# A change to a kernel

A Trainium2 kernel in raw Bass. Each change is traced through the code before it is run; then its result is given, and at the end why.

## The inputs

From the reference program:

~~~python
D_MODEL = 1024
BATCH = 1
SEQ = 512
DEPTH = 1
DEC_BATCH = 8
DEC_SEQ = 16
PAST_LEN = 512
CHUNK = 64
N_MEM = 256
EPS = 1e-6
GDN_HEADS = 4
GDN_DK = 128
GDN_DV = 128
GDN_CONV = 4
GDN_QK = GDN_HEADS * GDN_DK
GDN_V = GDN_HEADS * GDN_DV
GDN_CONV_DIM = 2 * GDN_QK + GDN_V
SC_DIM = 256
SC_GROUPS = 4
SC_CONV = 3
SB_HEADS = 4
SB_DH = 64
SB_W = SB_HEADS * SB_DH
SB_BLOCK = 128
D_MIX = GDN_V + SC_DIM + SB_W
IN_SIZES = (GDN_QK, GDN_QK, GDN_V, GDN_V, GDN_HEADS, GDN_HEADS,
            SC_DIM, SC_DIM, SC_DIM, SB_W, SB_W, SB_W)
D_IN = 2 * GDN_QK + 2 * GDN_V + 2 * GDN_HEADS + 3 * SC_DIM + 3 * SB_W
MEM_HEADS = 4
MEM_DH = 128
MEM_W = MEM_HEADS * MEM_DH
D_FF = 2816
FFN_CONV = 3
kernel_name = "hybrid_streaming_encoder_step"
F32 = jnp.float32
~~~

The reference program's inputs, by name, type and shape:

~~~text
x_prompt: float32 [1, 512, 1024]
x_sample: float32 [8, 16, 1024]
mem_prompt: float32 [1, 256, 1024]
state_gdn: float32 [1, 8, 4, 128, 128]
cache_gdn_conv: float32 [1, 8, 3, 1536]
cache_sc_conv: float32 [1, 8, 2, 256]
cache_sb_k: float32 [1, 8, 512, 4, 64]
cache_sb_v: float32 [1, 8, 512, 4, 64]
cache_mem_k: float32 [1, 8, 256, 4, 128]
cache_mem_v: float32 [1, 8, 256, 4, 128]
cache_ffn_conv: float32 [1, 8, 2, 2816]
norm_mix_g: float32 [1, 1024]
w_in: float32 [1, 1024, 3592]
gdn_conv_w: float32 [1, 4, 1536]
gdn_A_log: float32 [1, 4]
gdn_dt_bias: float32 [1, 4]
gdn_norm_g: float32 [1, 128]
sc_conv_w: float32 [1, 3, 256]
sc_norm_g: float32 [1, 256]
sb_norm_g: float32 [1, 256]
w_mix_out: float32 [1, 1024, 1024]
norm_mem_g: float32 [1, 1024]
mem_in_norm_g: float32 [1, 1024]
w_mq: float32 [1, 1024, 512]
w_mk: float32 [1, 1024, 512]
w_mv: float32 [1, 1024, 512]
mq_norm_g: float32 [1, 128]
mk_norm_g: float32 [1, 128]
w_mo: float32 [1, 512, 1024]
norm_ffn_g: float32 [1, 1024]
w_gate: float32 [1, 1024, 2816]
w_up: float32 [1, 1024, 2816]
ffn_conv_w: float32 [1, 3, 2816]
w_down: float32 [1, 2816, 1024]
~~~

## The kernel

This version passes the check below. Parts that the changes do not touch are left out, as marked.

~~~python
import concourse.bass as bass
from concourse import mybir
from contextlib import ExitStack
F32 = mybir.dt.float32
F32R = mybir.dt.float32r
ALU = mybir.AluOpType
ACT = mybir.ActivationFunctionType
AX = mybir.AxisListType
P = 128
D_MODEL, SEQ, DEC_BATCH, DEC_SEQ, PAST_LEN = 1024, 512, 8, 16, 512
KD = D_MODEL // P
TOK = SEQ + DEC_BATCH * DEC_SEQ
PT = SEQ // P
NT = TOK // P
# ... lines 15 to 18 left out
SC_DIM, SB_W, SB_DH = 256, 256, 64
D_IN = 3592
D_FF = 2816
FT = D_FF // P
GAB = 2048
SCOL = GAB + 2 * HEADS
CKCOL = SCOL + 3 * SC_DIM + SB_W
# ... lines 26 to 28 left out
BLK = 2048
# ... lines 30 to 35 left out
R2 = R1 + 2 * KD * TOK * 4
R3 = R2 + 6 * BLK * 4
R5 = R3 + FT * TOK * 4
def hybrid_step(nc, A, O):
    ctx = ExitStack()
    with ctx:
# ... lines 42 to 56 left out
        mhi = at("mhi", [P, KD, N_MEM], R0, F32R)
        mlo = at("mlo", [P, KD, N_MEM], R0 + KD * N_MEM * 4, F32R)
# ... lines 59 to 62 left out
        hhi = at("hhi", [P, KD, TOK], R1, F32R)
        hlo = at("hlo", [P, KD, TOK], R1 + KD * TOK * 4, F32R)
# ... lines 65 to 80 left out
        mxhi = at("mxhi", [P, KD, TOK], R3 + 4 * TOK * 4, F32R)
        mxlo = at("mxlo", [P, KD, TOK], R1, F32R)
# ... lines 83 to 87 left out
        wraw = [at(f"wraw{n}", [P, BLK], R2 + BLK * 4 * n) for n in range(2)]
        whi = [at(f"whi{n}", [P, BLK], R2 + BLK * 4 * (2 + n), F32R) for n in range(2)]
        wlo = [at(f"wlo{n}", [P, BLK], R2 + BLK * 4 * (4 + n), F32R) for n in range(2)]
# ... lines 91 to 111 left out
        act = at("act", [P, FT, TOK], R3)
# ... lines 113 to 133 left out
        w8raw = keep("w8raw", [P, KD, 8])
        w8hi = keep("w8hi", [P, KD, 8], F32R)
        w8lo = keep("w8lo", [P, KD, 8], F32R)
# ... lines 137 to 158 left out
        scst = keep("scst", [P, 2, 18])
        qbl = at("qbl", [P, 2, DEC_BATCH, 32], R0 + 15456)
        fcw = at("fcw", [P, FT, 3], R5)
        cacheF = at("cacheF", [P, FT, 16], R5 + 288)
        fcst = at("fcst", [P, FT, 18], R5 + 1696)
        strow = at("strow", [27, GDN_DIM], R1 + 24576)
        scsrow = at("scsrow", [18, SC_DIM], R1 + 24576 + 6144)
        frow = at("frow", [16, D_FF], R5 + 3296)
        fsrow = at("fsrow", [18, D_FF], R5 + 3296)
        assert at_r5[0] <= 229344, at_r5[0]
        assert R5 + 3296 + D_FF * 4 <= R5 + 15360
        bank = [ctx.enter_context(nc.psum_tensor(f"bank{b}", [P, 512], F32)) for b in range(8)]
        bank_full = [sem(f"bank_full{b}") for b in range(8)]
        bank_free = [sem(f"bank_free{b}") for b in range(8)]
        w_loaded = [sem(f"w_loaded{n}") for n in range(2)]
        s = {n: sem(n) for n in (
            "eps_ready", "ident_ready", "consts", "small_loaded", "gmin_loaded", "gmix_loaded", *[f"x_loaded{n}" for n in range(XIN)], "rstd_ready", "xn_ready", "h_hi_ready",
            "w_hi_ready", "w_lo_ready", "w8_ready", "kstep", "conv_done", "sig_ready", "silu_done", "sq_ready", "rinv_ready",
            "l2_done", "gates", "gates_act", "rhs_ready", "dif_ready", "dt_ready", "dtu_ready", "small_exp",
            "lt_ready", "xt0_ready", "lm_ready", "kd_ready", "vc_loaded0", "vc_loaded1", "vc_loaded2", "vc_loaded3",
            *[f"kc_loaded{n}" for n in range(DEC_BATCH)], "A_ready", "q_blocks", "st_loaded", "vm_ready", "sqf_ready", "rf_ready", "y_ready",
            "yhi_ready", "ylo_ready", "xres_loaded", "gm_loaded", "f_loaded", "qsq_ready", "qr_ready", "qm_ready",
            "max_ready", "prob_ready", *[f"mc_loaded{n}" for n in range(DEC_BATCH)], "om_hi", "ffn_conv", "ffn_silu", "ahi_ready",
            "alo_ready", "out_sb", "out_mk", "out_mv", "out_rows", "out_frows", "out_pstate", "out_sstate",
            "out_y", "dve_chain", "act_chain", "pool_chain")}
        def flat(t):
            return t[:, :, :].rearrange("p a b -> p (a b)")
        def quad(b):
            return bank[b][:, :].rearrange("p (a b) -> p a b", a=4)
        def conv_s(t):
            return t[:, PAD + SEQ:PAD + SEQ + DEC_BATCH * (PAD + DEC_SEQ)].rearrange("p (b t) -> p b t", b=DEC_BATCH)
        def tri(i):
            return uptri if i < PT else up16
        def mixed(f):
            return qkvz[:, f, :] if f < 4 else yb[:, f - 4, :] if f < 6 else yc[:, f - 6, :]
        def dest1(n, mem, x):
            return mem[:, :, n * P:(n + 1) * P] if n < 2 else x[:, :, (n - 2) * P:(n - 1) * P]
        def at_banks(n):
            return 1 if SB_ITEMS[n][0] == "p" else 2
        turns = [0] * 8
        use = {}
        ring_at = [0, 0]
        ksteps = [0]
        ends = {}
        def filled(eng, key):
            b, n = use[key]
            eng.wait_ge(bank_full[b], n)
            return b
        def evacuated(eng, key):
            b, n = use[key]
            eng.wait_ge(bank_free[b], n)
        def passed(eng, key):
            kind, what = ends[key]
            if kind == "bank":
                filled(eng, what)
            else:
                eng.wait_ge(s["kstep"], what)
        blocks = []
        def cols(w, c0, n=256):
            blocks.append((w[:, c0:c0 + n].rearrange("(k p) c -> p k c", p=P), KD, n))
            return len(blocks) - 1
        def rows(w, k0, nk, c0):
            blocks.append((w[k0 * P:(k0 + nk) * P, c0:c0 + 512].rearrange("(k p) c -> p k c", p=P), nk, 512))
            return len(blocks) - 1
        B_MK = [rows(A["w_mk"], k, 4, 0) for k in (0, 4)]
        B_MV = [rows(A["w_mv"], k, 4, 0) for k in (0, 4)]
        B_CQ = cols(A["w_in"], SCOL + 3 * SC_DIM)
        B_CK = [rows(A["w_in"], k, 4, CKCOL) for k in (0, 4)]
        B_SB, B_SC, B_SX = [cols(A["w_in"], SCOL + SC_DIM * n) for n in range(3)]
        B_QKV = [cols(A["w_in"], 256 * n) for n in range(6)]
        B_Z = [cols(A["w_in"], 256 * n) for n in (6, 7)]
        B_OUT = [[rows(A["w_mix_out"], k, 4, 512 * h) for k in (4, 0)] for h in range(2)]
        B_MQ = [cols(A["w_mq"], 256 * n) for n in range(2)]
        B_MO = [[rows(A["w_mo"], 0, 4, 512 * h)] for h in range(2)]
        B_GU = [(cols(A["w_gate"], 256 * n), cols(A["w_up"], 256 * n)) for n in range(FT // 2)]
        B_DN = [[rows(A["w_down"], k, min(4, FT - k), 512 * h) for k in range(0, FT, 4)] for h in range(2)]
        NB = len(blocks)
        def wv(t, i):
            _, nk, n = blocks[i]
            return t[i % 2][:, 0:nk * n].rearrange("p (k c) -> p k c", k=nk)
# ... lines 239 to 254 left out
        WOVEN = [(name, i, c) for name, i in [("sC", B_SC), ("sx", B_SX)] + [(("qkv", n), b) for n, b in enumerate(B_QKV)]
# ... lines 256 to 260 left out
        def _(pe):
            T = nc.tensor
            def take(key, long=False):
                if long:
                    b = RING + ring_at[1] % 2
                    ring_at[1] += 1
                else:
                    b = ring_at[0] % RING
                    ring_at[0] += 1
                turns[b] += 1
                use[key] = (b, turns[b])
                if turns[b] > 1:
                    pe.wait_ge(bank_free[b], turns[b] - 1)
                return b
            def done(ins, key):
                ins.then_inc(bank_full[use[key][0]], 1)
            def step(ins, key):
                ins.then_inc(s["kstep"], 1)
                ksteps[0] += 1
                ends[key] = ("k", ksteps[0])
            def across(name, i, hi, lo, cs=(0, 1)):
                pe.wait_ge(s["w_lo_ready"], i + 1)
                wh, wl = wv(whi, i), wv(wlo, i)
                for c in cs:
                    keys = [(name, c, h) for h in range(2)]
                    bs = [take(k) for k in keys]
                    for k in range(KD):
                        for w, parts in ((wh, (hi, lo)), (wl, (hi,))):
                            for h in range(2):
                                for a in parts:
                                    ins = T.matmul(bank[bs[h]][:, 0:HALF], w[:, k, c * P:(c + 1) * P],
                                                   a[:, k, h * HALF:(h + 1) * HALF],
                                                   start=(k == 0 and w is wh and a is hi),
                                                   stop=(k == KD - 1 and w is wl))
                                if k == KD - 1 and w is wl:
                                    done(ins, keys[h])
                ends[i] = ("bank", keys[1])
            def across_half(name, i, h):
                pe.wait_ge(s["w_lo_ready"], i + 1)
                wh, wl = wv(whi, i), wv(wlo, i)
                hs = slice(h * HALF, (h + 1) * HALF)
                for c in range(2):
                    b = take((name, c, h))
                    for k in range(KD):
                        cs = slice(c * P, (c + 1) * P)
                        o = bank[b][:, 0:HALF]
                        T.matmul(o, wh[:, k, cs], hhi[:, k, hs], start=(k == 0), stop=False)
                        T.matmul(o, wh[:, k, cs], hlo[:, k, hs], start=False, stop=False)
                        ins = T.matmul(o, wl[:, k, cs], hhi[:, k, hs], start=False, stop=(k == KD - 1))
                    done(ins, (name, c, h))
                if h == 1:
                    ends[i] = ("bank", (name, 1, 1))
            def down(name, half, blks, left, tiles, ready=None, behind=lambda i: None):
                keys = [(name, half, t) for t in range(tiles)]
                bs = [take(k) for k in keys]
                nk = sum(blocks[i][1] for i in blks)
                k = 0
                for i in blks:
                    pe.wait_ge(s["w_lo_ready"], i + 1)
                    wh, wl = wv(whi, i), wv(wlo, i)
                    for kk in range(blocks[i][1]):
                        if ready:
                            ready(half, k)
                        hi, lo = left(half, k)
                        for t in range(tiles):
                            o = bank[bs[t]][:, :]
                            T.matmul(o, hi[:, t * P:(t + 1) * P], wh[:, kk, :], start=(k == 0), stop=False)
                            T.matmul(o, hi[:, t * P:(t + 1) * P], wl[:, kk, :], start=False, stop=False)
                            ins = T.matmul(o, lo[:, t * P:(t + 1) * P], wh[:, kk, :], start=False, stop=(k == nk - 1))
                            if k == nk - 1:
                                done(ins, keys[t])
                        if k < nk - 1:
                            step(ins, (name, half, k))
                        else:
                            ends[(name, half, k)] = ("bank", keys[-1])
                        k += 1
                    ends[i] = ends[(name, half, k - 1)]
                    behind(i)
            def rows_tile(name, half, blks, left, t):
                b = take((name, half, t))
                k, tt = 0, slice(t * P, (t + 1) * P)
                nk = sum(blocks[i][1] for i in blks)
                for i in blks:
                    if t == 0:
                        pe.wait_ge(s["w_lo_ready"], i + 1)
                    wh, wl = wv(whi, i), wv(wlo, i)
                    for kk in range(blocks[i][1]):
                        hi, lo = left(half, k)
                        T.matmul(bank[b][:, :], hi[:, tt], wh[:, kk, :], start=(k == 0), stop=False)
                        T.matmul(bank[b][:, :], hi[:, tt], wl[:, kk, :], start=False, stop=False)
                        ins = T.matmul(bank[b][:, :], lo[:, tt], wh[:, kk, :], start=False, stop=(k == nk - 1))
                        k += 1
                    if t == NT - 1 and k < nk:
                        step(ins, i)
                done(ins, (name, half, t))
                if t == NT - 1:
                    ends[blks[-1]] = ("bank", (name, half, t))
            def turn_rows(kind, n, src, ready):
                pe.wait_ge(s["xn_ready"], ready)
                for g in range(2):
                    b = take((kind, n, g))
                    for j in range(4):
                        ins = T.transpose(bank[b][:, j * P:(j + 1) * P], src[:, (4 * g + j) * P:(4 * g + j + 1) * P],
# ... lines 364 to 481 left out
            pe.wait_ge(s["w8_ready"], 2)
            for h in range(2):
                b = take(("gates", h))
                hs = slice(h * HALF, (h + 1) * HALF)
                for k in range(KD):
                    T.matmul(bank[b][0:8, 0:HALF], w8hi[:, k, :], hhi[:, k, hs], start=(k == 0), stop=False)
                    T.matmul(bank[b][0:8, 0:HALF], w8hi[:, k, :], hlo[:, k, hs], start=False, stop=False)
                    ins = T.matmul(bank[b][0:8, 0:HALF], w8lo[:, k, :], hhi[:, k, hs], start=False, stop=(k == KD - 1))
                done(ins, ("gates", h))
            down("ck", 0, B_CK, lambda h, k: (hhi[:, k, :], hlo[:, k, :]), NT)
# ... lines 492 to 497 left out
            across("sB", B_SB, hhi, hlo)
# ... lines 499 to 519 left out
            def squares(c):
                pe.wait_ge(s["sq_ready"], c + 1)
# ... lines 522 to 525 left out
            for j in range(4):
                across(("z", j // 2), B_Z[j // 2], hhi, hlo, (j % 2,))
# ... lines 528 to 535 left out
            pe.wait_ge(s["conv_done"], 14)
# ... lines 537 to 721 left out
            down("out", 0, B_OUT[0], left_y, NT, ready_y)
            for n in range(NT):
                rows_tile("out", 1, B_OUT[1], left_y, n)
# ... lines 725 to 826 left out
            for bt in range(DEC_BATCH):
# ... lines 828 to 839 left out
                for half in range(2):
                    b2 = take(("mo", half, n)) if kk == 0 else use[("mo", half, n)][0]
                    wh, wl = wv(whi, B_MO[half][0]), wv(wlo, B_MO[half][0])
# ... lines 843 to 855 left out
            for j in range(FT):
                ins = T.transpose(bank[b][:, 16 * j:16 * j + 16], frow[:, j * P:(j + 1) * P], ident[0:16, 0:16])
# ... lines 858 to 861 left out
            across_half(("gate", 0), B_GU[0][0], 0)
            turn_norm3(4)
            across_half(("up", 0), B_GU[0][1], 0)
# ... lines 865 to 867 left out
            across_half(("gate", 0), B_GU[0][0], 1)
            across_half(("up", 0), B_GU[0][1], 1)
            for j in range(1, FT // 2):
                across(("gate", j), B_GU[j][0], hhi, hlo)
                across(("up", j), B_GU[j][1], hhi, hlo)
            def ready_a(h, k):
                pe.wait_ge(s["alo_ready"], FT * h + k + 1)
            def left_a(h, k):
                n = (FT * h + k) % KD
                return hhi[:, n, :], hlo[:, n, :]
            down("dn", 0, B_DN[0], left_a, NT, ready_a)
            pe.wait_ge(s["ffn_conv"], FT)
            for g in range(6):
                b = take(("frow", g))
                for j in range(4 * g, min(FT, 4 * g + 4)):
                    ins = T.transpose(bank[b][0:18, (j % 4) * P:(j % 4 + 1) * P], fcst[:, j, :], ident[:, :])
                done(ins, ("frow", g))
            down("dn", 1, B_DN[1], left_a, NT, ready_a)
        @block.sync
        def _(sp):
            D = sp.dma_start
            def load_w(i):
                if i >= 2:
                    sp.wait_ge(s["w_lo_ready"], i - 1)
                D(wv(wraw, i), blocks[i][0]).then_inc(w_loaded[i % 2], 16)
            def load_rows(n):
                if n >= XIN:
                    sp.wait_ge(s["xn_ready"], n - XIN + 1)
                src = A["mem_prompt"][n * P:(n + 1) * P, :] if n < 2 else \
                    A["x_prompt"][(n - 2) * P:(n - 1) * P, :] if n < 2 + PT else A["x_sample"]
                D(xin[n % XIN][:, :], src).then_inc(s[f"x_loaded{n % XIN}"], 16)
            load_w(0)
            load_rows(0)
            D(gmin[:, :], A["mem_in_norm_g"].partition_broadcast(P)).then_inc(s["gmin_loaded"], 16)
            load_rows(1)
            load_rows(2)
            D(gmix[:, :], A["norm_mix_g"].partition_broadcast(P)).then_inc(s["gmix_loaded"], 16)
            load_w(1)
            load_rows(3)
            load_rows(4)
            load_w(2)
# ... lines 909 to 915 left out
            for i in range(3, B_OUT[0][0]):
                load_w(i)
                if i == B_CK[0]:
                    for t in range(2):
                        evacuated(sp, ("mk", 0, t))
                    D(O["p_mem_k"].rearrange("(t p) c -> p t c", p=P), mkout[:, :, :]).then_inc(s["out_mk"], 16)
                    for t in range(2):
                        evacuated(sp, ("mv", 0, t))
                    D(O["p_mem_v"].rearrange("(t p) c -> p t c", p=P), memv[:, :, :]).then_inc(s["out_mv"], 16)
                if i == B_QKV[1]:
                    for t in range(NT):
                        evacuated(sp, ("ck", 0, t))
                    for col, name in ((0, "sb_k"), (256, "sb_v")):
                        D(O["p_" + name].rearrange("(t p) c -> p t c", p=P), ckv[:, 0:PT, col:col + 256])\
                            .then_inc(s["out_sb"], 16)
                        D(O["s_" + name], ckv[:, PT, col:col + 256]).then_inc(s["out_sb"], 16)
            def load_k(bt):
                D(kraw[bt][:, :, :], A["cache_sb_k"][bt].rearrange("(j p) c -> p j c", p=P))\
                    .then_inc(s[f"kc_loaded{bt}"], 16)
            def load_v(bt):
                D(vraw[bt % 4][:, :, :], A["cache_sb_v"][bt].rearrange("(j p) c -> p j c", p=P))\
                    .then_inc(s[f"vc_loaded{bt % 4}"], 16)
            for bt in range(4):
                sp.wait_ge(s["w_lo_ready"], B_Z[bt // 2] + 1)
                load_k(bt)
            for c in range(2):
                for h in range(2):
                    filled(sp, (("z", 1), c, h))
            for bt in range(4, DEC_BATCH):
                load_k(bt)
            load_v(0)
            load_v(1)
            for g in range(4):
                evacuated(sp, ("strow", g))
            D(O["p_gdn_conv"], strow[0:3, :]).then_inc(s["out_rows"], 16)
            D(O["s_gdn_conv"], strow[3:27, :]).then_inc(s["out_rows"], 16)
            D(O["p_sc_conv"], scsrow[0:2, :]).then_inc(s["out_rows"], 16)
            D(O["s_sc_conv"], scsrow[2:18, :]).then_inc(s["out_rows"], 16)
            sp.wait_ge(s["out_rows"], 64)
            load_v(2)
            load_v(3)
            for n in range(2):
                filled(sp, ("kc", 2 * n + 1, 1))
                load_w(B_OUT[0][n])
            for x in (0, 1):
                passed(sp, ("av", N_P + x))
                for b2 in range(2):
                    load_v(4 + 2 * x + b2)
            evacuated(sp, ("dX", LEVELS - 1, PT - 1))
            evacuated(sp, ("dX", SAMPLE_LEVELS - 1, PT))
            for bt in range(DEC_BATCH):
                D(stS[:, bt, :, :], A["state_gdn"][bt].rearrange("h k v -> k h v")).then_inc(s["st_loaded"], 16)
            for i in B_OUT[1]:
                load_w(i)
            evacuated(sp, ("dS", PT - 1))
            D(O["p_gdn_state"].rearrange("h k v -> k h v"), stP[(PT - 1) % 2][:, :, :]).then_inc(s["out_pstate"], 16)
            for h in range(HEADS):
                for g in range(2):
                    evacuated(sp, ("dSs", h, g))
            for bt in range(DEC_BATCH):
                D(O["s_gdn_state"][bt].rearrange("h k v -> k h v"), stS[:, bt, :, :]).then_inc(s["out_sstate"], 16)
            sp.wait_ge(s["ylo_ready"], 8)
# ... lines 978 to 980 left out
            D(frow[0:16, :], A["cache_ffn_conv"].rearrange("b t c -> (b t) c")).then_inc(s["f_loaded"], 16)
# ... lines 982 to 984 left out
            for i in range(B_OUT[1][1] + 1, B_GU[0][0]):
# ... lines 986 to 989 left out
            filled(sp, (("mq", 1), 1, 1))
            for bt in range(DEC_BATCH):
                load_mem(bt, "cache_mem_k")
            for bt in range(DEC_BATCH):
                filled(sp, ("km", bt, 1))
                load_mem(bt, "cache_mem_v")
            for i in range(B_GU[0][0], B_DN[1][0] + 2):
                load_w(i)
            for g in range(6):
                evacuated(sp, ("frow", g))
            D(O["p_ffn_conv"], fsrow[0:2, :]).then_inc(s["out_frows"], 16)
            D(O["s_ffn_conv"], fsrow[2:18, :]).then_inc(s["out_frows"], 16)
            for i in range(B_DN[1][0] + 2, NB):
                load_w(i)
            for half in range(2):
                for t in range(NT):
                    evacuated(sp, ("dn", half, t))
# ... lines 1007 to 1009 left out
            for name, n in (("out_sb", 4), ("out_mk", 1), ("out_mv", 1), ("out_rows", 4), ("out_frows", 2),
                            ("out_pstate", 1), ("out_sstate", DEC_BATCH), ("out_y", 2 * NT)):
                sp.wait_ge(s[name], 16 * n)
        @block.gpsimd
        def _(pool):
# ... lines 1015 to 1025 left out
            def cut_lo(i):
                pool.wait_ge(s["w_hi_ready"], i + 1)
                G.tensor_tensor(wv(wlo, i), wv(wraw, i), wv(whi, i).bitcast(F32), ALU.subtract)\
                    .then_inc(s["w_lo_ready"], 1)
            for i in range(4):
                cut_lo(i)
            pool.wait_ge(s["w8_ready"], 1)
            G.tensor_tensor(w8lo[:, :, :], w8raw[:, :, :], w8hi[:, :, :].bitcast(F32), ALU.subtract)\
                .then_inc(s["w8_ready"], 1)
            cut_lo(4)
            cut_lo(5)
# ... lines 1037 to 1057 left out
            G.tensor_copy(lmask[:, 0, :], ident[:, :])
            for l in range(1, LEVELS):
                m = 1 << l
                v = lmask[:, l, :].rearrange("p (a b) -> p a b", b=m)
                u = uptri[:, :].rearrange("p (a b) -> p a b", b=m)
                ins = sel(out=v, in_=u, compare_op=ALU.is_ge, fill=0.0, base=0, pattern=[[-m, P // m], [0, m]],
                          channel_multiplier=1)
            link(ins)
            link(G.tensor_copy(up16[:, :], lmask[:, 4, :]))
            for l in range(LEVELS):
                up = lmask[:, l + 1, :] if l < LEVELS - 1 else uptri[:, :]
                link(G.tensor_tensor(lmask[:, l, :], up, lmask[:, l, :], ALU.subtract))
            link(G.tensor_tensor(newi[:, 0:P], same16[:, :], up16[:, :], ALU.subtract))
            for q in range(1, 8):
                link(G.tensor_tensor(newi[:, 0:16], newi[:, 0:16], newi[:, 16 * q:16 * q + 16], ALU.add))
# ... lines 1073 to 1080 stand in the diff
                    pool.wait_ge(s["lt_ready"], i - 1)
                G.tensor_tensor(scr[8 + i % 2][:, :, :], scr[4 + i % 2][:, :, :],
                                spread(tri(i)[:, :], 1, [P, HEADS, P]), ALU.mult).then_inc(s["dtu_ready"], 1)
            decays(0)
            for i in range(NT):
                if i + 1 < NT:
                    decays(i + 1)
                evacuated(pool, ("brow", i))
                link(G.tensor_tensor(XT[:, i, :, :], LT[:, i, :, :], spread(lmask[:, 0, :], 1, [P, HEADS, P]), ALU.mult))
                G.tensor_tensor(XT[:, i, :, :], spread(ident[:, :], 1, [P, HEADS, P]), XT[:, i, :, :], ALU.subtract)\
                    .then_inc(s["xt0_ready"], 1)
            for n, (l, i) in enumerate(LM_ORDER):
                if n >= 2:
                    filled(pool, ("Y",) + LM_ORDER[n - 2])
                G.tensor_tensor(scr[4 + n % 2][:, :, :], LT[:, i, :, :], spread(lmask[:, l, :], 1, [P, HEADS, P]),
                                ALU.mult).then_inc(s["lm_ready"], 1)
            for i in B_OUT[0]:
                cut_lo(i)
            evacuated(pool, ("vn", PT))
            for h in range(HEADS):
                if h >= 2:
                    filled(pool, ("dSs", h - 2, 1))
                G.tensor_tensor(vmask[h % 2][:, :, :], spread(scr[8 + PT % 2][:, h, :], 1, [P, DEC_BATCH, P]),
                                spread(own8[:, :], 2, [P, DEC_BATCH, P]), ALU.mult).then_inc(s["vm_ready"], 1)
            for n, f in enumerate(GN):
                if n == 0:
                    filled(pool, ("o", PT))
# ... lines 1108 to 1114 stand in the diff
            V = nc.scalar.activation
            e = act_e
            chain = [0]
            def link(ins):
                chain[0] += 1
                ins.then_inc(s["act_chain"], 1)
                e.wait_ge(s["act_chain"], chain[0])
            def cut_hi(i):
                e.wait_ge(w_loaded[i % 2], 16 * (i // 2 + 1))
                if i >= 2:
                    passed(e, i - 2)
                V(wv(whi, i), wv(wraw, i), ACT.Copy).then_inc(s["w_hi_ready"], 1)
            def rstd(col, n=1, width=D_MODEL):
                link(V(stat[:, 1, col:col + n], stat[:, 0, col:col + n], ACT.Ln, bias=epsc[:, :], scale=1.0 / width))
                V(stat[:, 2, col:col + n], stat[:, 1, col:col + n], ACT.Exp, scale=-0.5).then_inc(s["rstd_ready"], 1)
# ... lines 1130 to 1166 left out
            V(w8hi[:, :, :], w8raw[:, :, :], ACT.Copy).then_inc(s["w8_ready"], 1)
# ... lines 1168 to 1177 left out
            def gate(ct):
                e.wait_ge(s["conv_done"], ct + 3)
                V(cb[ct % 2][:, PAD:PAD + TOK], qkvz[:, ct, :], ACT.Sigmoid).then_inc(s["sig_ready"], 1)
# ... lines 1181 to 1192 left out
            def l2(c):
# ... lines 1194 to 1200 left out
                V(rA[c % 2][:, :], rA[c % 2][:, :], ACT.Exp, scale=-0.5).then_inc(s["rinv_ready"], 1)
# ... lines 1202 to 1237 left out
            cut_hi(B_CK[1])
            cut_hi(B_SB)
# ... lines 1240 to 1242 left out
            cut_hi(B_SC)
# ... lines 1244 to 1252 left out
            for n, (name, i, c) in enumerate(WOVEN):
# ... lines 1254 to 1260 left out
                elif name != "sx":
                    if ct < 2:
                        e.wait_ge(s["conv_done"], ct + 1)
                    else:
                        e.wait_ge(s["silu_done"], ct - 1)
# ... lines 1266 to 1268 left out
                if n == 9:
                    e.wait_ge(s["conv_done"], 2)
# ... lines 1271 to 1274 left out
            for j in range(4):
                if j == 0:
                    cut_hi(B_Z[1])
# ... lines 1278 to 1344 left out
            for l in range(1, LEVELS):
# ... lines 1346 to 1351 left out
                if l in (4, 5):
                    cut_hi(B_OUT[0][l - 4])
# ... lines 1354 to 1486 left out
            for j in range(FT // 2):
# ... lines 1488 to 1505 left out
            nxt = B_DN[0][0] + 2
            for n in range(2 * FT):
                half, k = divmod(n, FT)
                if n >= KD:
                    passed(e, ("dn",) + divmod(n - KD, FT))
                else:
                    filled(e, (("up", FT // 2 - 1), 1, 1))
                evacuated(e, (("up", k // 2), k % 2, 0))
                evacuated(e, (("up", k // 2), k % 2, 1))
                V(hhi[:, n % KD, :], act[:, k, :], ACT.Copy).then_inc(s["ahi_ready"], 1)
                if n % 4 == 3 and n >= KD and nxt < NB:
                    cut_hi(nxt)
                    nxt += 1
            while nxt < NB:
                cut_hi(nxt)
                nxt += 1
        @block.vector
        def _(dve):
            V = nc.vector
            chain = [0]
            def link(ins):
# ... lines 1527 to 1532 stand in the diff
                for g in range(2):
                    lo_part.count += 1
                    dve.wait_ge(s["h_hi_ready"], lo_part.count)
                    b, _ = use[(kind, n, g)]
                    V.tensor_tensor(lo[:, 4 * g:4 * g + 4], quad(b), hi[:, 4 * g:4 * g + 4].bitcast(F32), ALU.subtract)\
                        .then_inc(bank_free[b], 1)
            lo_part.count = 0
            def scaled1(n):
                dve.wait_ge(s["gmin_loaded" if n < 2 else "gmix_loaded"], 16)
                dve.wait_ge(s["rstd_ready"], n + 1 if n < 5 else n + 3)
                if n >= 2:
                    filled(dve, ("norm1", n - 2, 1))
                V.scalar_tensor_tensor(out=xn[n % 2][:, :], in0=xin[n % XIN][:, :], scalar=stat[:, 2, n:n + 1],
                                       in1=(gmin if n < 2 else gmix)[:, :], op0=ALU.mult, op1=ALU.mult)\
# ... lines 1547 to 1560 left out
                b = filled(dve, ("mk", 0, t))
                for h in range(HEADS):
                    ins = V.scalar_tensor_tensor(out=mkout[:, t, h * P:(h + 1) * P], in0=bank[b][:, h * P:(h + 1) * P],
                                                 scalar=stat[:, 2, 17 + 4 * t + h:18 + 4 * t + h], in1=gmk[:, :],
                                                 op0=ALU.mult, op1=ALU.mult)
                ins.then_inc(bank_free[b], 1)
            lo1(3)
            scaled1(5)
            lo1(4)
            scaled1(6)
            lo1(5)
            lo1(6)
            b = filled(dve, ("cache", 0))
            V.tensor_copy(flat(cacheT), bank[b][:, 0:288])
            V.tensor_copy(flat(cacheS), bank[b][:, 288:320]).then_inc(bank_free[b], 1)
            for h in range(2):
                b = filled(dve, ("gates", h))
                V.tensor_copy(gT[:, h * HALF:(h + 1) * HALF], bank[b][0:8, 0:HALF]).then_inc(bank_free[b], 1)
            filled(dve, ("mv", 0, 1))
            link(V.memset(qbl[:, :, :, :], 0.0))
            for t in att_m:
                V.memset(t[:, 640:641], 1.0)
            for c in range(2):
                for h in range(2):
                    evacuated(dve, (("cq", 0), c, h))
            for h2 in range(2):
                r = slice(64 * h2, 64 * h2 + 64)
                ins = V.tensor_copy(qbl[r, :, :, 16 * h2:16 * h2 + 16],
                                    cq[r, :, SEQ:TOK].rearrange("p a (b t) -> p a b t", b=DEC_BATCH))
            ins.then_inc(s["q_blocks"], 1)
            b = filled(dve, ("gates", 2))
            V.tensor_copy(flat(gba), bank[b][:, 0:8 * NT]).then_inc(bank_free[b], 1)
            def conv(t, out, w, taps, state, npads):
                first = PAD + 1 - taps
                ts, os = conv_s(t), out[:, SEQ:TOK].rearrange("p (b t) -> p b t", b=DEC_BATCH)
                keep_n = taps - 1
                V.tensor_copy(state[:, 0:keep_n], t[:, PAD + SEQ - keep_n:PAD + SEQ])
                V.tensor_copy(state[:, keep_n:].rearrange("p (b t) -> p b t", b=DEC_BATCH),
                              ts[:, :, PAD + DEC_SEQ - keep_n:])
                for k in range(taps):
                    a, bb = t[:, first + k:first + k + SEQ], ts[:, :, first + k:first + k + DEC_SEQ]
                    if k == 0:
                        V.tensor_scalar(out[:, 0:SEQ], a, w[:, 0:1], None, ALU.mult)
                        ins = V.tensor_scalar(os, bb, w[:, 0:1], None, ALU.mult)
                    else:
                        V.scalar_tensor_tensor(out=out[:, 0:SEQ], in0=a, scalar=w[:, k:k + 1], in1=out[:, 0:SEQ],
                                               op0=ALU.mult, op1=ALU.add)
                        ins = V.scalar_tensor_tensor(out=os, in0=bb, scalar=w[:, k:k + 1], in1=os,
# ... lines 1609 to 1614 left out
            def gdn_conv(ct):
                t = cb[ct % 2]
                if ct >= 2:
                    dve.wait_ge(s["silu_done"], ct - 1)
# ... lines 1619 to 1621 left out
                conv(t, qkvz[:, ct, :], gcw[:, ct, :], 4, cst[:, ct, :], 3).then_inc(s["conv_done"], 1)
            def silu(ct):
                dve.wait_ge(s["sig_ready"], ct + 1)
                V.tensor_tensor(qkvz[:, ct, :], qkvz[:, ct, :], cb[ct % 2][:, PAD:PAD + TOK], ALU.mult)\
                    .then_inc(s["silu_done"], 1)
            def square(c):
                if c < 2:
                    passed(dve, ("av", N_P - 1))
                    dve.wait_ge(s["silu_done"], c + 1)
                if c >= 2:
                    filled(dve, ("l2", c - 2, 1))
                V.tensor_tensor(sqA[c % 2][:, :], qkvz[:, c, :], qkvz[:, c, :], ALU.mult).then_inc(s["sq_ready"], 1)
            def unit(c):
                dve.wait_ge(s["rinv_ready"], c + 1)
                V.scalar_tensor_tensor(out=qkvz[:, c, :], in0=qkvz[:, c, :], scalar=DK ** -0.5 if c < 4 else 1.0,
                                       in1=rA[c % 2][:, :], op0=ALU.mult, op1=ALU.mult).then_inc(s["l2_done"], 1)
            def short_conv(c):
# ... lines 1639 to 1655 left out
                V.tensor_tensor(yb[:, c, :], yb[:, c, :], scC[:, c, :], ALU.mult).then_inc(s["conv_done"], 1)
# ... lines 1657 to 1671 left out
                for g in range(3):
                    b = filled(dve, ("strow", g))
                    V.tensor_copy(strow[:, g * 512:(g + 1) * 512], bank[b][0:27, :]).then_inc(bank_free[b], 1)
                b = filled(dve, ("strow", 3))
                V.tensor_copy(scsrow[:, :], bank[b][0:18, 0:SC_DIM]).then_inc(bank_free[b], 1)
            def beta_decay():
                evacuated(dve, ("gates", 2))
                V.tensor_tensor(gtmp[:, 3], gba[:, :, 4:8], spread(dtb[:, :], 1, [P, NT, HEADS]), ALU.add)\
                    .then_inc(s["gates_act"], 1)
                dve.wait_ge(s["gates_act"], 2)
                link(V.tensor_scalar(gtmp[:, 0], gtmp[:, 0], 1.0, None, ALU.add))
                V.reciprocal(beta[:, :, :], gtmp[:, 0])
                link(V.tensor_scalar(gtmp[:, 2], gtmp[:, 3], 0.0, None, ALU.max))
                link(V.tensor_tensor(gtmp[:, 2], gtmp[:, 2], gtmp[:, 1], ALU.add))
# ... lines 1686 to 1700 stand in the diff
            for c in range(8):
                unit(c)
                if c + 2 < 8:
                    square(c + 2)
                if c == 1:
                    beta_decay()
                if c == 3:
                    strow_part()
            dve.wait_ge(s["l2_done"], 8)
            for t in att_m:
                ins = V.memset(t[:, 640:641], 1.0)
            link(ins)
            for n in range(N_P, NI):
                weights(n)
            passed(dve, ("av", NI - 1))
            def decay_part(i):
# ... lines 1717 to 1719 left out
                V.tensor_tensor(gcs[:, i, 2, :], gcs[:, i, 1, :], gcs[:, i, 0, :], ALU.subtract).then_inc(s["dif_ready"], 1)
# ... lines 1721 to 1723 left out
                for h in range(HEADS):
                    ins = V.tensor_scalar(scr[4 + i % 2][:, h, :], bank[b][:, h * P:(h + 1) * P], gcs[:, i, 0, h:h + 1], 0.0,
                                          ALU.subtract, ALU.min)
# ... lines 1727 to 1762 left out
            for l in range(1, LEVELS):
# ... lines 1764 to 1766 left out
                for i in TILES_AT[l]:
                    b = filled(dve, ("dX", l, i))
                    V.tensor_tensor(XT[:, i, :, :], XT[:, i, :, :], quad(b), ALU.subtract).then_inc(bank_free[b], 1)
# ... lines 1770 to 1821 left out
            def add_res(name, half, t):
                b = filled(dve, (name, half, t))
                c = slice(512 * half, 512 * half + 512)
                V.tensor_tensor(xres[:, t, c], xres[:, t, c], bank[b][:, :], ALU.add).then_inc(bank_free[b], 1)
# ... lines 1826 to 1836 left out
            for n in range(NT):
                add_res("out", 0, n)
            dve.wait_ge(s["gm_loaded"], 16)
            for n in range(NT):
                add_res("out", 1, n)
# ... lines 1842 to 1874 left out
            def om_part(i):
# ... lines 1876 to 1878 left out
                V.tensor_tensor(omlo[:, :, c], quad(b), omhi[:, :, c].bitcast(F32), ALU.subtract).then_inc(bank_free[b], 1)
# ... lines 1880 to 1902 left out
            def add_mem(n):
                add_res("mo", 0, n)
                add_res("mo", 1, n)
# ... lines 1906 to 1920 left out
            b = filled(dve, ("cacheF", 0))
            V.tensor_copy(flat(cacheF), bank[b][:, 0:16 * FT]).then_inc(bank_free[b], 1)
            evacuated(dve, ("cacheF", 0))
            scaled_rows("norm3", 4, 12, gffn, xn3)
            for t in cb:
                ins = V.memset(t[:, 0:PAD], 0.0)
            link(ins)
            norm_lo("norm3", 3)
            norm_lo("norm3", 4)
            for j in range(FT // 2):
                for c in range(2):
                    ct = 2 * j + c
                    t = cb[ct % 2]
                    pads(t, cacheF[:, ct, :], 2)
# ... lines 1935 to 1940 stand in the diff
                    for h in range(2):
# ... lines 1942 to 1962 stand in the diff
        "cache_mem_k", "cache_mem_v", "cache_ffn_conv", "norm_mix_g", "w_in", "gdn_conv_w", "gdn_A_log", "gdn_dt_bias",
        "gdn_norm_g", "sc_conv_w", "sc_norm_g", "sb_norm_g", "w_mix_out", "norm_mem_g", "mem_in_norm_g", "w_mq", "w_mk",
        "w_mv", "mq_norm_g", "mk_norm_g", "w_mo", "norm_ffn_g", "w_gate", "w_up", "ffn_conv_w", "w_down"]
_SHAPES = {"x_prompt": (512, 1024), "x_sample": (128, 1024), "mem_prompt": (256, 1024), "state_gdn": (8, 4, 128, 128),
           "cache_gdn_conv": (8, 3, 1536), "cache_sc_conv": (8, 2, 256), "cache_sb_k": (8, 512, 256),
           "cache_sb_v": (8, 512, 256), "cache_mem_k": (8, 256, 512), "cache_mem_v": (8, 256, 512),
           "cache_ffn_conv": (8, 2, 2816)}
_OUTS = [("y_prompt", (512, 1024), (1, 512, 1024)), ("y_sample", (128, 1024), (8, 16, 1024)),
         ("p_gdn_state", (4, 128, 128), (1, 1, 4, 128, 128)), ("p_gdn_conv", (3, 1536), (1, 1, 3, 1536)),
         ("p_sc_conv", (2, 256), (1, 1, 2, 256)), ("p_sb_k", (512, 256), (1, 1, 512, 4, 64)),
         ("p_sb_v", (512, 256), (1, 1, 512, 4, 64)), ("p_mem_k", (256, 512), (1, 1, 256, 4, 128)),
         ("p_mem_v", (256, 512), (1, 1, 256, 4, 128)), ("p_ffn_conv", (2, 2816), (1, 1, 2, 2816)),
         ("s_gdn_state", (8, 4, 128, 128), (1, 8, 4, 128, 128)), ("s_gdn_conv", (24, 1536), (1, 8, 3, 1536)),
         ("s_sc_conv", (16, 256), (1, 8, 2, 256)), ("s_sb_k", (128, 256), (1, 8, 16, 4, 64)),
         ("s_sb_v", (128, 256), (1, 8, 16, 4, 64)), ("s_ffn_conv", (16, 2816), (1, 8, 2, 2816))]
def kernel(**inputs):
# ... lines 1979 to 1983 left out
    for name in _INS:
# ... lines 1985 to 1987 left out
        A[name] = nc.dram_tensor(f"in_{name}", a.shape, F32, kind="ExternalInput").ap()
# ... lines 1989 to 1993 left out
~~~

## The check

Each version is built for the chip and then run in the instruction-level simulator with its race detector on. The run must end, and the outputs must be finite and agree with the reference within bounds. A version can fail by a data race, a semaphore race, a deadlock, NaN or inf, wrong values, a read of memory that it has not written, or a refusal by the build. The simulator fills memory that was never written with NaN and refuses most reads of bytes that still belong to an earlier tile.

## Change 1, to the kernel above

~~~diff
--- before.py
+++ after.py
@@ -1073,8 +1073,6 @@
             link(G.tensor_copy(newm[0:64, 96:112], newi[0:64, 0:16]))
             link(G.tensor_copy(newm[64:P, 112:128], newi[64:P, 0:16]))
             G.tensor_scalar(newi[:, :], newm[:, :], -1.0, 1.0, ALU.mult, ALU.add).then_inc(s["consts"], 1)
-            for i in range(6, B_OUT[0][0]):
-                cut_lo(i)
             def decays(i):
                 pool.wait_ge(s["dt_ready"], i + 1)
                 if i >= 2:
@@ -1108,7 +1106,7 @@
                 pool.wait_ge(s["yhi_ready"], n + 1)
                 G.tensor_tensor(mxlo[:, f, :], mixed(f), mxhi[:, f, :].bitcast(F32), ALU.subtract)\
                     .then_inc(s["ylo_ready"], 1)
-            for i in range(B_OUT[0][1] + 1, NB):
+            for i in range(B_OUT[1][0], B_GU[0][0]):
                 cut_lo(i)
         @block.scalar
         def _(act_e):
@@ -1527,6 +1525,10 @@
                 chain[0] += 1
                 ins.then_inc(s["dve_chain"], 1)
                 dve.wait_ge(s["dve_chain"], chain[0])
+            def cut_lo(i):
+                dve.wait_ge(s["w_hi_ready"], i + 1)
+                V.tensor_tensor(wv(wlo, i), wv(wraw, i), wv(whi, i).bitcast(F32), ALU.subtract)\
+                    .then_inc(s["w_lo_ready"], 1)
             for t in cb:
                 V.memset(t[:, 0:PAD], 0.0)
             def lo_part(kind, n, hi, lo):
@@ -1686,15 +1688,19 @@
                 V.scalar_tensor_tensor(out=gdec[:, :, :], in0=gtmp[:, 2], scalar=-1.0,
                                        in1=spread(nA[:, :], 1, [P, NT, HEADS]), op0=ALU.mult, op1=ALU.mult)\
                     .then_inc(s["gates"], 1)
+            cut_lo(B_SC)
             for n, (name, i, c) in enumerate(WOVEN):
                 ct = n - 4
                 if name == "sx":
                     short_conv(c)
                 elif ct >= 0:
                     gdn_conv(ct)
+                if c == 0:
+                    cut_lo(i + 1)
                 weights(n)
                 if ct >= 1:
                     silu(ct - 1)
+            cut_lo(B_Z[1])
             silu(11)
             square(0)
             square(1)
@@ -1935,6 +1941,7 @@
                     for h in range(2):
                         evacuated(dve, (("gate", j), c, h))
                     conv(t, act[:, ct, :], fcw[:, ct, :], 3, fcst[:, ct, :], 2).then_inc(s["ffn_conv"], 1)
+                cut_lo(28 + 2 * j)
                 for c in range(2):
                     ct = 2 * j + c
                     dve.wait_ge(s["ffn_silu"], ct + 1)
@@ -1942,21 +1949,27 @@
                         b = filled(dve, (("up", j), c, h))
                         hs = slice(h * HALF, (h + 1) * HALF)
                         V.tensor_tensor(act[:, ct, hs], act[:, ct, hs], bank[b][:, 0:HALF], ALU.mult).then_inc(bank_free[b], 1)
+                cut_lo(29 + 2 * j)
             def act_lo(n):
                 half, k = divmod(n, FT)
                 dve.wait_ge(s["ahi_ready"], n + 1)
                 V.tensor_tensor(hlo[:, n % KD, :], act[:, k, :], hhi[:, n % KD, :].bitcast(F32), ALU.subtract)\
                     .then_inc(s["alo_ready"], 1)
-            for n in range(FT + 4):
+            nxt = B_DN[0][0] + 2
+            for n in range(2 * FT):
+                if n == FT + 6:
+                    for t in range(NT):
+                        add_res("dn", 0, t)
+                    for g in range(6):
+                        b = filled(dve, ("frow", g))
+                        w = min(4, FT - 4 * g) * P
+                        V.tensor_copy(fsrow[:, 512 * g:512 * g + w], bank[b][0:18, 0:w]).then_inc(bank_free[b], 1)
                 act_lo(n)
-            for n in range(NT):
-                add_res("dn", 0, n)
-            for g in range(6):
-                b = filled(dve, ("frow", g))
-                w = min(4, FT - 4 * g) * P
-                V.tensor_copy(fsrow[:, 512 * g:512 * g + w], bank[b][0:18, 0:w]).then_inc(bank_free[b], 1)
-            for n in range(FT + 4, 2 * FT):
-                act_lo(n)
+                if n % 4 == 3 and n >= KD:
+                    cut_lo(nxt)
+                    nxt += 1
+            for i in range(nxt, NB):
+                cut_lo(i)
             for n in range(NT):
                 add_res("dn", 1, n)
 _INS = ["x_prompt", "x_sample", "mem_prompt", "state_gdn", "cache_gdn_conv", "cache_sc_conv", "cache_sb_k", "cache_sb_v",
~~~

### Trace

1. Hunks in order.
 - Pool, 1073: removes `for i in range(6, B_OUT[0][0]): cut_lo(i)`. This touches `wlo`, `wraw`, `whi` and `w_lo_ready`.
 - Pool, 1108: the last loop becomes `range(B_OUT[1][0], B_GU[0][0])`.
 - Vector, 1527: defines `cut_lo` on the Vector queue with the same operands and semaphores.
 - Vector, 1686: `cut_lo(B_SC)`, then `cut_lo(i + 1)` for each `c == 0` trip of WOVEN, then `cut_lo(B_Z[1])`.
 - Vector, 1935 and 1942: `cut_lo(28 + 2 * j)` and `cut_lo(29 + 2 * j)`.
 - Vector tail: `act_lo` merged into one loop, with `add_res("dn", 0, t)` and the `frow` copies at n = 22 + 6 = 28, and further `cut_lo(nxt)`.

2. Block numbers, from the order of the `rows`/`cols` calls. B_MK = 0, 1. B_MV = 2, 3. B_CQ = 4. B_CK = 5, 6. B_SB = 7, B_SC = 8, B_SX = 9. B_QKV = 10 to 15. B_Z = 16, 17. B_OUT = [18, 19], [20, 21]. B_MQ = 22, 23. B_MO = 24, 25. B_GU = (26, 27) to (46, 47), since FT // 2 = 11. B_DN = 48 to 53 and 54 to 59, with 22 k-tiles in fours giving six blocks a half. NB = 60.

3. Legality of the Vector `cut_lo`. It is a `tensor_tensor` subtract over three SBUF views of one shape, all starting at partition 0, so no start quadrants differ. The same expression form is used by Vector in `act_lo`. No operand is in PSUM and nothing new is allocated. This closes.

4. Who cuts each block before the change? Pool does `range(4)`, then 4, 5, then 6 to 17, then 18, 19, then 20 to 59. Each block is cut once, and `w_lo_ready` reaches i + 1 when block i is cut.

5. Who cuts each block after? Pool prints 0 to 5, then 18, 19, then 20 to 25. In Vector, `cut_lo(B_SC)` is 8. WOVEN starts with ("sC", 8), and c == 0 gives 9. ("sx", 9) gives 10, ("qkv", 0) with i = 10 gives 11, and the last, i = 15, gives 16. `cut_lo(B_Z[1])` gives 17. The FFN loop gives 28, 29 at j = 0, 38, 39 at j = 5, and 48, 49 at j = 10. The tail begins at nxt = 50. n = 11, 15, ..., 43 are nine trips for 50 to 58, and the last loop gives 59. Blocks 6, 7, 26 and 27 are in neither list.

6. Could an unprinted line cut 6 and 7? The hunk offsets are 0 at 1073, -2 at 1108 and 1527, +2 at 1686, +6 at 1935 and +7 at 1942. They match the lines added and removed in the printed hunks, so no hidden hunk exists. `cut_lo` was local to the Pool function and Vector's is new, so unchanged Vector lines cannot call it. Pool lines 1037 to 1057 are unchanged. A cut of 6 or 7 there would have run twice in the passing version, once again in the removed loop, and would have put the count ahead of the i + 1 rule. So blocks 6 and 7 have no cut.

7. Values at the first affected point. Pool's six cuts bring `w_lo_ready` to 6. The PE runs `down("ck", 0, B_CK, ...)`. For block 5, `pe.wait_ge(s["w_lo_ready"], 6)` passes. For block 6, `wait_ge(s["w_lo_ready"], 7)` needs a seventh increment.

8. Which increment could be the seventh? On Vector the first candidate is `cut_lo(8)`, which waits for `w_hi_ready` >= 9. `w_hi_ready` reaches 9 only after the Scalar engine's `cut_hi(8)`, which waits for `w_loaded[0]` >= 16 * 5 = 80, that is, the fifth load on slot 0, block 8. The sync queue issues it in `load_w(8)`, after `sp.wait_ge(s["w_lo_ready"], 7)`. That is the same seventh increment. The cycle is sync, Scalar, Vector, sync.

9. A second leg of the same cycle: `cut_hi(8)` also does `passed(e, 6)`. `ends[6]` is set by `down` to the last "ck" bank, and that bank fills only once the PE gets through block 6, which is waiting for 7. This leg alone blocks as well.

10. Could Pool supply the seventh? Its next cut is block 18, waiting for `w_hi_ready` >= 19, and it stands behind `decays` and the level masks. `w_hi_ready` stays at 8 or less, since `cut_hi(8)` never issues. No other printed instruction increments `w_lo_ready`. No timing avoids this: every route to 7 needs a value that itself follows 7.

11. Does a race or bad read come first? Up to this point the cuts for blocks 0 to 5 are on Pool in the same places as before, and no new Vector cut has started. `wlo0` for block 6 is not read, because the PE is stopped before it. So no stale or unwritten bytes are consumed.

12. Later places, briefly. The pair 26, 27 is also uncut: Pool stops at 25 and Vector starts at 28, so `across_half(("gate", 0), 26, 0)` waiting for 27 would meet the same shortage. In the tail, the `frow` copies at n = 28 precede later `act_lo` trips much as the old split at FT + 4 did. Neither place is reached.

13. Weighing. The omission of blocks 6 and 7 is certain on every schedule and is met first, at the "ck" projection. The gap at 26 and 27 is second and unreached. The operands are legal, so the build's operand checks have nothing to object to. The forecast is that PE, sync, Scalar and Vector stand still with `w_lo_ready` at 6 and the run never ends.

Verdict before the run: it deadlocks (chance of passing: 3 in 100).

### Result

The version deadlocked.

~~~text
DeadlockException: Deadlock detected!
simulate(): machine quiescent with 57 timeline(s) still parked — deadlock:
  core 0 I-659: parked on SemWait { wait: SyncWait { sync_type: semaphore, id: 132, ant_name: Some("w_lo_ready"), wait_mode: sem_ge_imm, wait_value: Some(7), wait_reg: None }, receive_overhead_ns: 29 }
~~~

## Trying a fix

Steps 5 to 8 found this: timeline I-659 is parked on `w_lo_ready` for 7, and blocks 6 and 7 have no `cut_lo`. Blocks 26 and 27 need cuts too. Pool's old places serve, with Vector's block 8 ordered after Pool's block 7.

~~~diff
--- before.py
+++ after.py
@@ -1074,4 +1074,6 @@
             link(G.tensor_copy(newm[64:P, 112:128], newi[64:P, 0:16]))
             G.tensor_scalar(newi[:, :], newm[:, :], -1.0, 1.0, ALU.mult, ALU.add).then_inc(s["consts"], 1)
+            for i in range(B_CK[1], B_SC):
+                cut_lo(i)
             def decays(i):
                 pool.wait_ge(s["dt_ready"], i + 1)
@@ -1107,5 +1109,5 @@
                 G.tensor_tensor(mxlo[:, f, :], mixed(f), mxhi[:, f, :].bitcast(F32), ALU.subtract)\
                     .then_inc(s["ylo_ready"], 1)
-            for i in range(B_OUT[1][0], B_GU[0][0]):
+            for i in range(B_OUT[1][0], B_GU[0][1] + 1):
                 cut_lo(i)
         @block.scalar
@@ -1689,4 +1691,5 @@
                                        in1=spread(nA[:, :], 1, [P, NT, HEADS]), op0=ALU.mult, op1=ALU.mult)\
                     .then_inc(s["gates"], 1)
+            dve.wait_ge(s["w_lo_ready"], B_SC)
             cut_lo(B_SC)
             for n, (name, i, c) in enumerate(WOVEN):
~~~

Every block from 0 to 59 is now cut once. The new wait for 8 keeps Vector's increment for block 8 behind Pool's for block 7. Block 28 follows the evacuation of the second gate half, which the PE computes after waiting for 28. The risk is a cycle through left-out Scalar or Vector lines around the moved cuts, or an unordered later handover; the printed order shows none. Chance of passing: 77 in 100.

The patched version passed the check.

The pass confirms that the program ends with right values and no race reported; the patched version was not run on a chip. The patch cures the fault by supplying the missing cuts. It leaves blocks 6, 7, 26 and 27 on Pool, so for these four nothing moves, and makes Vector wait before block 8. No run tested that wait, or the cuts of 26 and 27, alone.

## Why change 1 failed

The rule comes from the code: a wait with no reachable increment never ends. Before the change one Pool queue cut every block in order, so each count stood for its block and none was missing. A chip would hang as well, since the code holds no other increment to release it.

The trace in hindsight. The forecast was right. Steps 5 to 8 decided it and hold, as do the block numbers, the hunk offsets and the nine tail trips on a recount. Step 6 argued about left-out lines, but from the printed hunk offsets and the local scope of `cut_lo`, so it was no guess.

The result settles the wait for 7. The shortage at 26 and 27 in step 12 was not reached; the patched version does not have it.

The trace did not weigh that two engines now increment `w_lo_ready`. The patched version keeps one semaphore and orders block 8 after block 7 by a wait. Block 17 on Vector and block 18 on Pool are another such handover, and printed lines order it: `load_w` for block 18 stands behind `filled(sp, (("z", 1), c, h))`, and the PE fills those banks only after its wait for 18.

To carry over. When a loop of numbered work is moved from one engine to another, list every index from the printed ranges on both engines and check that each is done once, before the first wait that counts it. Where both engines then raise one counter, check at each handover that the later increment is ordered after the earlier increments, or after every wait that counts on them.
